# A change to a kernel

A Trainium2 kernel in raw Bass for eight cores. Each change is traced through the code before it is run; then its result is given, and at the end why.

## The inputs

From the reference program:

~~~python
D_MODEL = 1024
BATCH = 8
SEQ = 8192
DEPTH = 1
HEAD_DIM = 64
N_Q_HEADS = 8
N_KV_HEADS = 2
GQA_GROUP = N_Q_HEADS // N_KV_HEADS
D_ATTN = N_Q_HEADS * HEAD_DIM
D_KV = N_KV_HEADS * HEAD_DIM
D_CONV = D_MODEL - D_ATTN
D_MIX = D_ATTN + D_CONV
D_IN = D_ATTN + 2 * D_KV + 3 * D_CONV
WINDOW = 128
BLOCK = 128
CONV_WIDTH = 3
D_FF = 2816
ROPE_THETA = 10000.0
EPS = 1e-6
N_MOD = 6
def setup_inputs(seed: int = 0) -> dict:
    key = jax.random.key(seed)
    ks = jax.random.split(key, 20)
    f32 = jnp.float32
    nrm = lambda k, shape, scale: (jax.random.normal(k, shape, f32) * scale)
    gain = lambda k, shape: 1.0 + 0.05 * jax.random.normal(k, shape, f32)
    L = DEPTH
    return {
        "x": jax.random.normal(ks[0], (BATCH, SEQ, D_MODEL), f32),
        "c": jax.random.normal(ks[1], (BATCH, D_MODEL), f32),
        "positions": jnp.arange(SEQ, dtype=jnp.int32)[None, :]
                     + jax.random.randint(ks[2], (BATCH, 1), 0, 4096, dtype=jnp.int32),
        "ada_w": nrm(ks[3], (L, D_MODEL, N_MOD * D_MODEL), 0.5 * D_MODEL ** -0.5),
        "ada_b": nrm(ks[4], (L, N_MOD * D_MODEL), 0.02),
        "norm1_g": gain(ks[5], (L, D_MODEL)),
        "w_in": nrm(ks[6], (L, D_MODEL, D_IN), D_MODEL ** -0.5),
        "b_in": nrm(ks[7], (L, D_IN), 0.02),
        "conv_w": nrm(ks[8], (L, CONV_WIDTH, D_CONV), CONV_WIDTH ** -0.5),
        "attn_sinks": nrm(ks[9], (L, N_Q_HEADS), 0.5),
        "out_norm_attn_g": gain(ks[10], (L, D_ATTN)),
        "out_norm_conv_g": gain(ks[11], (L, D_CONV)),
        "w_o": nrm(ks[12], (L, D_MIX, D_MODEL), D_MIX ** -0.5),
        "norm2_g": gain(ks[13], (L, D_MODEL)),
        "w_up": nrm(ks[14], (L, D_MODEL, 2 * D_FF), D_MODEL ** -0.5),
        "ffn_conv_w": nrm(ks[15], (L, CONV_WIDTH, D_FF), CONV_WIDTH ** -0.5),
        "ffn_conv_b": nrm(ks[16], (L, D_FF), 0.02),
        "w_down": nrm(ks[17], (L, D_FF, D_MODEL), D_FF ** -0.5),
        "final_norm_g": gain(ks[18], (D_MODEL,)),
    }
~~~

## The kernel

This version passes the check below. Parts that the changes do not touch are left out, as marked.

~~~python
import math
from contextlib import ExitStack
import numpy as np
import concourse.bass as bass
import concourse.mybir as mybir
from concourse.bass_utils import run_bass_kernel_spmd
F32 = mybir.dt.float32
BF16 = mybir.dt.bfloat16
I32 = mybir.dt.int32
AF = mybir.ActivationFunctionType
ALU = mybir.AluOpType
D = 1024
DFF = 2816
NJ = DFF // 128
T = 512
EPS = 1e-6
C1 = 6.28125
C2 = 2 * math.pi - 6.28125
NWI = 2
NWU = 4
NA1 = 3
NWD = 8
DNB = 4
NSG = 4
A_KIND = ["q", "q", "q", "q", "k"] + ["xs", "gb", "gc"] * 4
DELTA = 0.10
MSPAN = 0.84
def staged(n, names, cost):
    for t in range(n + len(names) - 1):
        for s in range(len(names) - 1, -1, -1):
            if 0 <= t - s < n:
                yield names[s], t - s
        yield None, cost
def weight_units():
    yield from (("ada", v, kc) for v in (0, 1) for kc in range(8))
    yield from (("win", p, h) for p in range(9) for h in range(2))
    yield from (("ada", 2, kc) for kc in range(8))
    yield from (("wo", kc, 0) for kc in range(8))
    yield from (("ada", v, kc) for v in (3, 4, 5) for kc in range(8))
    yield from (("wup", j, h) for j in range(4) for h in range(2))
    for t in range(NJ):
        if 0 < t < NJ - 3:
            yield from (("wup", t + 3, h) for h in range(2))
        yield "wdn", t, 0
UNITS = list(weight_units())
def pieces(kind, i):
    for u, (k, p, _) in enumerate(UNITS):
        if k == kind and p == i:
            yield "st", u
def mixer_order(c):
    yield "rope_a", 0
    yield None, 2.0
# ... lines 53 to 101 left out
    for st in staged(4, ["sc", "pv", "anorm", "ayn", "atr", "aev"], 2.2):
        yield st
        if st[0] is None:
            yield from late[:2]
            late = late[2:]
    for st in staged(8, ["wo", "wo_ev"], 2.2):
        yield st
        if st[0] is None:
            yield from late[:2]
            late = late[2:]
    yield from late
    yield "sq2", 0
    yield None, 2.0
    yield "rstd2", 0
    yield None, 2.0
    for i in range(4):
        yield "xn2", i
        yield None, 1.2
    yield from staged(4, ["tr2", "ev2"], 2.2)
def ffn_order(c):
    for t in range(NJ + 3):
        if t >= 3:
            yield "mul", t - 3
        if t < NJ:
            yield "gate", t
        if t in (1, 2):
            yield "ldx", t - 1
        if 1 <= t < NJ + 1:
            yield "val", t - 1
            yield "conv", t - 1
        if 2 <= t < NJ + 2:
            yield "silu", t - 2
        if c == 0 and 0 < t < NJ - 3:
            yield from pieces("wup", t + 3)
        if c == 0 and t < NJ:
            yield from pieces("wdn", t)
        yield None, 3.6 if 0 < t < NJ else 1.8 if t <= NJ else 0.5
    for ph in range(2):
        for j in range(0, NJ, DNB):
            yield "dn", ph * NJ + j
            yield None, 1.1 * min(DNB, NJ - j)
        for tt in range(4):
            yield "dn_ev", ph * 4 + tt
            if tt % 2 == 1:
                yield None, 1.0
    yield "sq3", 0
    yield None, 1.0
    yield "rstd3", 0
    yield None, 1.0
    for hf in range(2):
        yield "fin", hf
        yield None, 1.0
def schedule(NCH):
    out = [(n, 0, i) for n, i in mixer_order(0) if n is not None]
    ffn = [(n, c, i) for c in range(NCH) for n, i in ffn_order(c)]
    mix = [(n, c, i) for c in range(1, NCH) for n, i in mixer_order(c)]
    TF = sum(i for n, i in ffn_order(0) if n is None)
    TM = sum(i for n, i in mixer_order(0) if n is None)
    tf = tm = 0.0
    fi = mi = 0
    started = 0
    while fi < len(ffn) or mi < len(mix):
        if mi < len(mix) and (fi >= len(ffn) or tm <= tf):
            n, c, i = mix[mi]
            if c != started:
                started = c
                tm = max(tm, c - 1 + DELTA)
                continue
            mi += 1
            if n is None:
                tm += i / TM * MSPAN
            else:
                out.append((n, c, i))
        else:
            n, c, i = ffn[fi]
            fi += 1
            if n is None:
                tf += i / TF
            else:
                out.append((n, c, i))
    return out
def score_tiles(c, qb):
    kbs = (["prev"] if c * 4 + qb > 0 else []) + ["cur"]
    return [(g, kb) for g in range(2) for kb in kbs]
# ... lines 186 to 188 left out
    def use(key, bank):
        uses[key] = (bank, count[bank])
        count[bank] += 1
# ... lines 192 to 212 left out
        elif n in ("atr", "wo"):
# ... lines 214 to 224 left out
def build_nc(S):
    NCH = S // T
# ... lines 227 to 229 left out
    def din(name, shape, dt=F32):
        return nc.dram_tensor(name, shape, dt, kind="ExternalInput").ap()
# ... lines 232 to 255 left out
    out_d = nc.dram_tensor("out", [S, D], F32, kind="ExternalOutput").ap()
    ws_bf = nc.dram_tensor("ws_bf", [9 + NJ, 128, 8 * 256], BF16, kind="Internal").ap()
    wdn_bf = nc.dram_tensor("wdn_bf", [DFF, D], BF16, kind="Internal").ap()
    with ExitStack() as stack:
        def sb(name, shape, dt=F32):
            return stack.enter_context(nc.sbuf_tensor("sb_" + name, shape, dt))
        def sem(name):
            return stack.enter_context(nc.semaphore(name))
        ps = [stack.enter_context(nc.psum_tensor(f"ps{i}", [128, 512], F32)) for i in range(8)]
        psb = [p[:].bitcast(BF16) for p in ps]
        xin = [sb(f"xin{i}", [128, 4, D]) for i in range(2)]
# ... lines 267 to 275 left out
        qkraw = sb("qkraw", [128, 5, T], BF16)
        qr = sb("qr", [128, 4, T], BF16)
        kz = [[sb(f"kz{s}{g}", [128, T], BF16) for g in range(2)] for s in range(2)]
        posi = sb("posi", [128, T], I32)
        cosT = sb("cosT", [128, T])
        sinT = sb("sinT", [128, T])
        t1 = sb("t1", [128, T])
        t2 = sb("t2", [128, T])
# ... lines 284 to 287 left out
        xn = [pT_all[:, 2 * i:2 * i + 2, :].rearrange("p a t -> p (a t)") for i in range(4)]
# ... lines 289 to 291 left out
        ub = [sb(f"ub{i}", [128, T + 2]) for i in range(2)]
        ucar = sb("ucar", [128, 4, 2])
        cbuf = [sb(f"cbuf{i}", [128, T]) for i in range(2)]
# ... lines 295 to 304 left out
        rs_y = sb("rs_y", [128, 24])
# ... lines 306 to 344 left out
        ps_free = [sem(f"ps{b}_free") for b in range(8)]
# ... lines 346 to 354 left out
        d_pos = sem("d_pos")
        d_wi = [sem(f"d_wsi{i}") for i in range(NWI)]
        d_wu = [sem(f"d_wsu{i}") for i in range(NWU)]
        d_wd = [sem(f"d_wdn{i}") for i in range(NWD)]
        s_ca = sem("act_ca")
        s_const = sem("dve_const")
        s_ada = sem("pe_ada_shift")
        s_castv = sem("dve_cast")
        s_castp = sem("pool_cast")
        s_mod = sem("dve_mod")
        s_rr = sem("dve_rr")
        s_trig = sem("act_trig")
        s_sq = sem("act_sq")
        s_sqa = sem("act_sq_attn")
        s_sq3 = sem("act_sq_final")
        s_xn = sem("dve_xn")
        s_c0 = sem("act_conv0")
        s_ysq = sem("act_ysq")
        s_qk = sem("dve_qk")
        s_ynb = sem("dve_ynb")
        s_car = sem("act_carry")
        s_fix = sem("pool_carry")
        s_fixc = sem("pool_fix")
        s_silu = sem("act_silu")
        s_wd = sem("pe_wdn")
        s_fin = sem("dve_fin")
        s_rstd = [sem(f"pool_rstd{w}") for w in range(3)]
        s_rsa = sem("pool_rstd_attn")
        v_seq = sem("dve_seq")
        a_seq = sem("act_seq")
        s_rcs = sem("pool_rstd_conv")
        p_seq = sem("pool_seq")
        def freed(key):
            b, n = uses[key]
            return ps_free[b], n + 1
        def filled(key):
            b, n = uses[key]
            return ps_full[b], n + 1
        def on_pool(u):
            return UNITS[u][0] in ("ada", "win", "wup")
        def cast(u):
            return (s_castp if on_pool(u) else s_castv), sum(on_pool(x) == on_pool(u) for x in range(u + 1))
        unit_no = {x: u for u, x in enumerate(UNITS)}
        def target(u):
            kind, p, h = UNITS[u]
            if kind == "ada":
                return adasb[p][:, h, :]
            if kind == "wo":
                return Wo_sb[:, p, :]
            if kind == "wdn":
                return wd_ob[p % 2][:]
            buf = wsi[p % NWI] if kind == "win" else wsu[p % NWU]
            return buf[:, 4 * h:4 * h + 4, :].rearrange("p k n -> p (k n)")
        def source(u):
            kind, p, h = UNITS[u]
            if kind == "ada":
                return adaw_d[h * 128:(h + 1) * 128, p * D:(p + 1) * D]
            if kind == "wo":
                return wo_d[p * 128:(p + 1) * 128, :]
            if kind == "wdn":
                return wdn_d[p * 128:(p + 1) * 128, :]
            return (winl_d if kind == "win" else wupl_d)[p, :, h * D:(h + 1) * D]
        def wait_target(e, u):
# ... lines 418 to 421 left out
            elif kind == "ada" and p == 4:
                e.wait_ge(*filled(("g", 0, 1)))
            elif kind == "wo":
                e.wait_ge(*filled(("modc", 0, 0)))
            elif kind == "win" and p >= NWI:
                e.wait_ge(*filled(("win", 0, 2 * (p - NWI) + 1)))
                e.wait_ge(d_swi[p % NWI], 16 * (p // NWI))
            elif kind == "wup" and p >= NWU:
                e.wait_ge(*filled(("val", 0, p - NWU)))
                e.wait_ge(d_swu[p % NWU], 16 * (p // NWU))
            elif kind == "wdn" and p >= 2:
                e.wait_ge(d_wdo[p % 2], 16 * (p // 2))
        def loads(k, first, n):
            return sum(x % n == k % n for x in range(first, k + 1))
        block = stack.enter_context(nc.Block())
        @block.tensor
        def _(e):
            def start_use(key):
                b, n = uses[key]
                if n > 0:
                    e.wait_ge(ps_free[b], n)
                return ps[b], psb[b], ps_full[b]
            e.wait_ge(s_const, 2)
            for n, c, i in order:
                sK = c % 2
                if n == "ada":
                    e.wait_ge(*cast(unit_no["ada", i, 6]))
# ... lines 449 to 453 left out
                                ins = e.matmul(p[:, :], lhsT=ca_rep[:, kc, :], rhs=adasb[i][:, kc, h * 512:(h + 1) * 512],
                                               start=kc == 0, stop=kc == 7)
                            ins.then_inc(full, 1)
                    else:
                        w = i // 3
                        if i % 3 == 0:
                            start_use(("modc", 0, w))
                        for oc in range(8):
                            col = (i % 3) * 8 + oc
                            for kc in range(8):
                                ins = e.matmul(ps[0][:, col:col + 1], lhsT=adasb[i][:, kc, oc * 128:(oc + 1) * 128],
                                               rhs=ca_bf[:, kc:kc + 1], start=kc == 0, stop=kc == 7)
                        ins.then_inc(s_ada if i % 3 == 0 else ps_full[0], 1)
                elif n in ("tr1", "tr2"):
                    if i == 0:
                        e.wait_ge(s_xn, 8 * c + (8 if n == "tr2" else 4))
                    _, pb, full = start_use((n, c, i))
                    for kc in (2 * i, 2 * i + 1):
                        for tt in range(4):
                            col = (kc % 2) * T + tt * 128
                            ins = e.transpose(pb[:, col:col + 128], xn[tt][:, kc * 128:(kc + 1) * 128], ident_b[:])
                    ins.then_inc(full, 1)
                elif n == "win":
                    k = c * 9 + min(i // 2, 8)
                    buf = wsi[k % NWI]
                    if i % 2 == 0 and i < 18:
                        if c == 0:
                            e.wait_ge(*cast(unit_no["win", k, 0]))
                            e.wait_ge(*cast(unit_no["win", k, 1]))
                        else:
                            e.wait_ge(d_wi[k % NWI], 16 * loads(k, 9, NWI))
# ... lines 485 to 504 left out
                elif n == "rope_mm":
                    e.wait_ge(*freed(("win", c, i)))
                    p, _, full = start_use((n, c, i))
                    e.matmul(p[:, :], lhsT=rperm_b[:], rhs=qkraw[:, i, :], start=True, stop=True).then_inc(full, 1)
                elif n == "sc":
                    if i == 0:
                        e.wait_ge(s_qk, 5 * (c + 1))
                    for k, (g, kb) in enumerate(score_tiles(c, i)):
                        if kb == "cur" or i > 0:
# ... lines 514 to 521 left out
                elif n == "pv":
                    tiles = score_tiles(c, i)
                    if i == 0:
                        e.wait_ge(*freed(("win", c, 20)))
                    for k in range(len(tiles)):
                        e.wait_ge(*freed(("sc", c, i * 4 + k)))
# ... lines 528 to 545 left out
                elif n == "wo":
                    tt, h = divmod(i, 2)
                    if i == 0:
                        e.wait_ge(*freed(("win", c, 16)))
                        if c == 0:
                            e.wait_ge(*cast(unit_no["wo", 7, 0]))
# ... lines 552 to 557 left out
                elif n in ("gate", "val"):
# ... lines 559 to 564 left out
                    if n == "gate" and i == 0:
                        for tt in range(4):
                            e.wait_ge(*freed(("tr2", c, tt)))
                    off = 0 if n == "gate" else 128
                    p, _, full = start_use((n, c, i))
# ... lines 570 to 592 left out
        def _(e):
# ... lines 594 to 597 left out
            for n, c, i in order:
                slot = c % 2
                if n == "trig":
                    e.wait_ge(s_rr, c + 1)
                    if c == 0:
                        e.wait_ge(s_const, 2)
                    e.activation(out=sinT[:], in_=rr[:], func=AF.Sin)
                    na += 1
                    e.activation(out=absr[:], in_=rr[:], func=AF.Abs).then_inc(a_seq, 1)
                    e.wait_ge(a_seq, na)
                    e.activation(out=cosT[:], in_=absr[:], func=AF.Sin, bias=halfpi[:, 0:1], scale=-1.0).then_inc(s_trig, 1)
                elif n == "sq1":
                    e.wait_ge(s_trig, c + 1)
                    for tt in range(4):
                        if tt % 2 == 0:
                            if c < 2:
                                e.wait_ge(d_xf[c][tt // 2], 16)
                            else:
                                e.wait_ge(d_x[slot][tt // 2], 16 * (c // 2))
                        if 8 * c + tt > 0:
                            e.wait_ge(s_sq, 8 * c + tt)
# ... lines 619 to 640 left out
                elif n in ("ev1", "ev2"):
# ... lines 642 to 645 left out
                    b, _ = uses[key]
                    e.wait_ge(*filled(key))
                    for kc in (2 * i, 2 * i + 1):
                        ins = e.activation(out=hT[:, kc, :], in_=psb[b][:, (kc % 2) * T:(kc % 2 + 1) * T],
                                           func=AF.Identity, bias=sh[:, kc:kc + 1], scale=ac[:, kc:kc + 1])
                    ins.then_inc(ps_free[b], 1)
                elif n == "win_ev" and i < 17:
                    key = ("win", c, i)
# ... lines 654 to 656 left out
                    if kind in ("q", "k"):
                        e.wait_ge(*filled(key))
                        e.activation(out=qkraw[:, i, :], in_=ps[b][:, :], func=AF.Identity,
                                     bias=bcol[:, i:i + 1]).then_inc(ps_free[b], 1)
                    elif kind == "xs":
                        e.wait_ge(*filled(key))
                        if cc >= 2:
                            e.wait_ge(*freed(("win", c, i - 5)))
                        e.activation(out=xs_sb[cc % 2][:], in_=ps[b][:, :], func=AF.Identity,
                                     bias=bcol[:, i:i + 1]).then_inc(ps_free[b], 1)
                    elif kind == "gb":
                        e.wait_ge(*freed(key))
                        e.activation(out=cbuf[cc % 2][:], in_=ub[cc % 2][:, 2:T + 2], func=AF.Copy,
                                     scale=cw[:, cc * 3 + 2:cc * 3 + 3]).then_inc(s_c0, 1)
                    else:
                        e.wait_ge(*freed(key))
                        e.activation(out=ysq[cc][:], in_=yT[:, 4 + cc, :], func=AF.Square).then_inc(s_ysq, 1)
                elif n == "sc":
                    for k in range(len(score_tiles(c, i))):
                        key = ("sc", c, i * 4 + k)
                        b, _ = uses[key]
                        e.wait_ge(*filled(key))
                        e.activation(out=pT[(i * 4 + k) % 8], in_=ps[b][:, :], func=AF.Exp,
                                     scale=0.125).then_inc(ps_free[b], 1)
                elif n == "anorm":
                    e.wait_ge(*freed(("pv", c, 2 * i + 1)))
# ... lines 683 to 687 left out
                elif n == "aev":
                    key = ("atr", c, i)
                    b, _ = uses[key]
                    e.wait_ge(*filled(key))
                    e.activation(out=yT[:, 0:4, i * 128:(i + 1) * 128],
                                 in_=psb[b][:, 0:512].rearrange("p (k t) -> p k t", k=4),
                                 func=AF.Copy).then_inc(ps_free[b], 1)
                elif n == "conv":
                    k = c * NJ + i
                    b, _ = uses[("gate", c, i)]
                    e.wait_ge(*filled(("gate", c, i)))
                    if k >= NA1:
                        e.wait_ge(*freed(("val", *divmod(k - NA1, NJ))))
# ... lines 701 to 704 left out
                    if c > 0 and i == 0:
                        e.wait_ge(s_fixc, 2 * c)
                    e.activation(out=gcar[:, i, :], in_=ps[b][:, T - 2:T], func=AF.Copy).then_inc(s_car, 1)
                elif n == "silu":
                    k = c * NJ + i
# ... lines 710 to 714 left out
        def _(e):
# ... lines 716 to 731 left out
            e.wait_ge(s_ca, 2)
            e.tensor_copy(out=ca_bf[:], in_=ca[:]).then_inc(s_const, 1)
            e.tensor_copy(out=ca_rep, in_=ca[:, :].unsqueeze(2).broadcast_to([128, 8, 128])).then_inc(s_const, 1)
            for n, c, i in order:
                slot = sK = c % 2
                if n == "st" and not on_pool(i):
                    kind, p, _ = UNITS[i]
                    wait_target(e, i)
                    if kind == "wo":
                        if p == 0:
                            e.wait_ge(*freed(("g", 0, 1)))
                        e.scalar_tensor_tensor(out=target(i), in0=stg[i % NSG][:], scalar=gcat[:, p:p + 1], in1=g_b[0],
                                               op0=ALU.mult, op1=ALU.mult).then_inc(s_castv, 1)
                    elif kind == "wdn":
                        if p == 0:
                            e.wait_ge(*freed(("g", 1, 1)))
                        e.tensor_tensor(out=target(i), in0=stg[i % NSG][:], in1=g_b[1], op=ALU.mult).then_inc(s_castv, 1)
                elif n == "gev":
                    e.wait_ge(*filled(("g", i, 0)))
                    e.wait_ge(*filled(("g", i, 1)))
                    for h in range(2):
                        b, _ = uses[("g", i, h)]
                        e.tensor_tensor(out=g_b[i][:, h * 512:(h + 1) * 512], in0=ps[b][:, :],
                                        in1=g_b[i][:, h * 512:(h + 1) * 512], op=ALU.add).then_inc(ps_free[b], 1)
                elif n == "mod":
                    k = 16 * i
                    ac, ng = ((a1c, n1g), (a2c, n2g))[i]
                    e.wait_ge(*filled(("modc", 0, i)))
                    e.tensor_tensor(out=modc[:, k:k + 16], in0=ps[0][:, 0:16], in1=adabc[:, k:k + 16],
                                    op=ALU.add).then_inc(ps_free[0], 1)
                    e.wait_ge(*freed(("modc", 0, i)))
                    e.scalar_tensor_tensor(out=ac[:], in0=modc[:, k + 8:k + 16], scalar=1.0, in1=ng[:],
                                           op0=ALU.add, op1=ALU.mult).then_inc(s_mod, 1)
                elif n == "rope_a":
                    e.wait_ge(d_pos, 16 * (c + 1))
                    if c > 0:
                        e.wait_ge(*freed(("wo", c - 1, 7)))
                    e.tensor_copy(out=kf[:], in_=posi[:]).then_inc(v_seq, 1)
                    e.wait_ge(v_seq, nv + 1)
                    e.tensor_scalar(out=ang[:], in0=kf[:], scalar1=invf[:, 0:1], scalar2=None, op0=ALU.mult).then_inc(v_seq, 1)
                    e.wait_ge(v_seq, nv + 2)
                    e.tensor_scalar(out=cosT[:], in0=ang[:], scalar1=1.0 / (2 * math.pi), scalar2=None,
                                    op0=ALU.mult).then_inc(v_seq, 1)
                    e.wait_ge(v_seq, nv + 3)
                    e.tensor_copy(out=posi[:], in_=cosT[:]).then_inc(v_seq, 1)
                    e.wait_ge(v_seq, nv + 4)
                    e.tensor_copy(out=kf[:], in_=posi[:]).then_inc(v_seq, 1)
                    nv += 5
                elif n == "rope_b":
                    e.wait_ge(v_seq, nv)
                    e.scalar_tensor_tensor(out=rr[:], in0=kf[:], scalar=-C1, in1=ang[:], op0=ALU.mult, op1=ALU.add).then_inc(v_seq, 1)
                    e.wait_ge(v_seq, nv + 1)
                    e.scalar_tensor_tensor(out=rr[:], in0=kf[:], scalar=-C2, in1=rr[:], op0=ALU.mult, op1=ALU.add).then_inc(v_seq, 1)
                    e.wait_ge(v_seq, nv + 2)
                    nv += 2
                    e.tensor_scalar(out=rr[:], in0=rr[:], scalar1=3.1415925, scalar2=-3.1415925, op0=ALU.min,
                                    op1=ALU.max).then_inc(s_rr, 1)
                elif n in ("xn1", "xn2"):
                    w = int(n == "xn2")
                    if i == 0:
                        e.wait_ge(s_rstd[w], c + 1)
                    if i == 0 and n == "xn1" and c > 0:
                        e.wait_ge(*filled(("tr2", c - 1, 3)))
                    e.tensor_scalar(out=xn[i], in0=xin[slot][:, i, :], scalar1=rs_y[:, 4 * w + i:4 * w + i + 1],
                                    scalar2=None, op0=ALU.mult).then_inc(s_xn, 1)
                elif n == "win_ev" and i >= 17:
                    key = ("win", c, i)
                    b, _ = uses[key]
                    e.wait_ge(*filled(key))
                    e.tensor_tensor(out=Vaug[sK][:, i - 17, :, 0:64], in0=ps[b][:, 0:128].rearrange("p (g d) -> p g d", g=2),
                                    in1=bv_b[:].rearrange("p (g d) -> p g d", g=2), op=ALU.add).then_inc(ps_free[b], 1)
                elif n == "win_ev" and A_KIND[i] == "gb":
                    key = ("win", c, i)
                    b, _ = uses[key]
                    cc = (i - 5) // 3
                    s2 = cc % 2
                    bc = bcol[:, i:i + 1]
                    e.wait_ge(v_seq, nv)
                    e.tensor_copy(out=ub[s2][:, 0:2], in_=ucar[:, cc, :])
                    e.wait_ge(*filled(key))
                    e.wait_ge(*freed(("win", c, i - 1)))
                    if 4 * c + cc >= 2:
                        e.wait_ge(s_c0, 4 * c + cc - 1)
                    e.scalar_tensor_tensor(out=ub[s2][:, 2:T + 2], in0=ps[b][:, :], scalar=bc, in1=xs_sb[s2][:],
                                           op0=ALU.add, op1=ALU.mult).then_inc(ps_free[b], 1)
                    e.wait_ge(*freed(key))
                    e.tensor_copy(out=ucar[:, cc, :], in_=ub[s2][:, T:T + 2])
                    e.wait_ge(s_c0, 4 * c + cc + 1)
                    e.scalar_tensor_tensor(out=cbuf[s2][:], in0=ub[s2][:, 1:T + 1], scalar=cw[:, cc * 3 + 1:cc * 3 + 2],
                                           in1=cbuf[s2][:], op0=ALU.mult, op1=ALU.add).then_inc(v_seq, 1)
                    e.wait_ge(v_seq, nv + 1)
                    e.scalar_tensor_tensor(out=cbuf[s2][:], in0=ub[s2][:, 0:T], scalar=cw[:, cc * 3:cc * 3 + 1],
                                           in1=cbuf[s2][:], op0=ALU.mult, op1=ALU.add).then_inc(v_seq, 1)
                    nv += 2
                elif n == "win_ev" and A_KIND[i] == "gc":
                    key = ("win", c, i)
                    b, _ = uses[key]
                    cc = (i - 5) // 3
                    e.wait_ge(v_seq, nv)
                    e.wait_ge(*filled(key))
                    e.scalar_tensor_tensor(out=yT[:, 4 + cc, :], in0=ps[b][:, :], scalar=bcol[:, i:i + 1],
                                           in1=cbuf[cc % 2][:], op0=ALU.add, op1=ALU.mult).then_inc(ps_free[b], 1)
                elif n == "rope_ev":
                    key = ("rope_mm", c, i)
                    b, _ = uses[key]
                    if i == 0:
                        e.wait_ge(s_trig, c + 1)
                    if 5 * c + i > 0:
                        e.wait_ge(s_qk, 5 * c + i)
                    e.wait_ge(*freed(("win", c, i)))
                    e.tensor_tensor(out=t1[:], in0=qkraw[:, i, :], in1=cosT[:], op=ALU.mult)
                    e.wait_ge(*filled(key))
                    e.tensor_tensor(out=t2[:], in0=ps[b][:, :], in1=sinT[:], op=ALU.mult).then_inc(ps_free[b], 1)
                    e.wait_ge(*freed(key))
                    if i < 4:
                        e.tensor_tensor(out=qr[:, i, :], in0=t1[:], in1=t2[:], op=ALU.add).then_inc(s_qk, 1)
                    else:
                        e.tensor_tensor(out=kz[sK][0][0:64, :], in0=t1[0:64, :], in1=t2[0:64, :], op=ALU.add)
                        e.tensor_tensor(out=kz[sK][1][64:128, :], in0=t1[64:128, :], in1=t2[64:128, :],
                                        op=ALU.add).then_inc(s_qk, 1)
                elif n == "css":
                    b, _ = uses[(n, c, 0)]
                    e.wait_ge(*filled((n, c, 0)))
                    e.tensor_scalar(out=rs_v[:, 16:20], in0=ps[b][:, 0:4], scalar1=EPS, scalar2=None,
                                    op0=ALU.add).then_inc(ps_free[b], 1)
                elif n == "anorm":
                    if 4 * c + i > 0:
                        e.wait_ge(s_sqa, 4 * c + i)
                    for g in range(2):
                        b, _ = uses[("pv", c, 2 * i + g)]
                        e.wait_ge(*filled(("pv", c, 2 * i + g)))
                        po = ps[b][:, 0:260].rearrange("p (h d) -> p h d", h=4)
                        ins = e.tensor_tensor(out=den[:, g * 4:(g + 1) * 4], in0=po[:, :, 64],
                                              in1=esink[:, g * 4:(g + 1) * 4], op=ALU.add)
                    ins.then_inc(v_seq, 1)
                    e.wait_ge(v_seq, nv + 1)
                    e.reciprocal(out=rec[:], in_=den[:]).then_inc(v_seq, 1)
                    e.wait_ge(v_seq, nv + 2)
                    nv += 2
                    if 4 * c + i > 0:
                        e.wait_ge(s_ynb, 4 * c + i)
                    for g in range(2):
                        b, _ = uses[("pv", c, 2 * i + g)]
                        po = ps[b][:, 0:260].rearrange("p (h d) -> p h d", h=4)
                        e.tensor_tensor(out=yat[:, g * 256:(g + 1) * 256].rearrange("p (h d) -> p h d", h=4),
                                        in0=po[:, :, 0:64],
                                        in1=rec[:, g * 4:(g + 1) * 4].unsqueeze(2).broadcast_to([128, 4, 64]),
                                        op=ALU.mult).then_inc(ps_free[b], 1)
                elif n == "ayn":
                    e.wait_ge(s_rsa, 4 * c + i + 1)
                    if i >= 2:
                        e.wait_ge(*filled(("atr", c, i - 2)))
                    if i == 0:
                        e.wait_ge(s_rcs, c + 1)
                    e.tensor_scalar(out=ynb[i % 2][:], in0=yat[:], scalar1=rs_y[:, 12 + i:13 + i],
                                    scalar2=rc_i[:, i:i + 1], op0=ALU.mult, op1=ALU.mult).then_inc(s_ynb, 1)
                elif n == "wo_ev":
                    tt, h = divmod(i, 2)
                    key = ("wo", c, i)
                    b, _ = uses[key]
                    e.wait_ge(*filled(key))
                    xc = xin[slot][:, tt, h * 512:(h + 1) * 512]
                    e.scalar_tensor_tensor(out=xc, in0=ps[b][:, :], scalar=rs_y[:, 16 + tt:17 + tt], in1=xc,
                                           op0=ALU.mult, op1=ALU.add).then_inc(ps_free[b], 1)
                elif n == "conv":
                    k = c * NJ + i
# ... lines 898 to 900 left out
                    e.scalar_tensor_tensor(out=a1[:, 1:T], in0=ps[b][:, 0:T - 1], scalar=fcw[:, i * 3 + 1:i * 3 + 2],
                                           in1=a1[:, 1:T], op0=ALU.mult, op1=ALU.add).then_inc(v_seq, 1)
                    nv += 1
                    e.wait_ge(v_seq, nv)
                    e.scalar_tensor_tensor(out=a1[:, 2:T], in0=ps[b][:, 0:T - 2], scalar=fcw[:, i * 3:i * 3 + 1],
                                           in1=a1[:, 2:T], op0=ALU.mult, op1=ALU.add).then_inc(ps_free[b], 1)
                elif n == "mul":
                    k = c * NJ + i
                    b, _ = uses[("val", c, i)]
                    e.wait_ge(s_silu, k + 1)
                    e.wait_ge(*filled(("val", c, i)))
                    e.tensor_tensor(out=fT[:, i, :], in0=a1b[k % NA1][:], in1=ps[b][:, :], op=ALU.mult).then_inc(ps_free[b], 1)
                elif n == "dn_ev":
                    ph, tt = divmod(i, 4)
                    e.wait_ge(*filled(("dn", c, i)))
                    xc = xin[slot][:, tt, ph * 512:(ph + 1) * 512]
                    e.tensor_tensor(out=xc, in0=xc, in1=ps[tt][:, :], op=ALU.add).then_inc(ps_free[tt], 1)
                elif n == "fin":
                    e.wait_ge(s_rstd[2], c + 1)
                    if c == 0 and i == 0:
                        e.wait_ge(d_gfin, 16)
                    for tt in (i * 2, i * 2 + 1):
                        e.scalar_tensor_tensor(out=xin[slot][:, tt, :], in0=xin[slot][:, tt, :], scalar=rs_y[:, 8 + tt:9 + tt],
                                               in1=gfin_b[:], op0=ALU.mult, op1=ALU.mult).then_inc(s_fin, 1)
        @block.gpsimd
        def _(e):
            np_ = 0
            def add_eps(cols, src, np_):
                e.tensor_scalar(out=rs_v[:, cols], in0=src, scalar1=EPS, scalar2=None, op0=ALU.add).then_inc(p_seq, 1)
                e.wait_ge(p_seq, np_ + 1)
                return np_ + 1
            def load_pos(c):
                e.dma_start(out=posi[:], in_=pos_d[0:1, c * T:(c + 1) * T].partition_broadcast(128)).then_inc(d_pos, 16)
            load_pos(0)
            e.wait_ge(s_const, 2)
            for n, c, i in order:
                if n == "st":
# ... lines 938 to 955 left out
                elif n == "conv":
                    k = c * NJ + i
                    if c > 0:
                        e.wait_ge(*freed(("gate", c, i)))
                        e.tensor_tensor(out=a1b[k % NA1][:, 0:2], in0=a1b[k % NA1][:, 0:2], in1=gfix[:, i, :],
                                        op=ALU.add).then_inc(s_fix, 1)
                elif n == "silu" and i == NJ - 1 and c + 1 < NCH:
                    w0, w1 = fcw3[:, :, 0:1], fcw3[:, :, 1:2]
                    e.wait_ge(s_car, (c + 1) * NJ)
                    if c > 0:
                        e.wait_ge(s_fix, c * NJ)
                    e.tensor_tensor(out=gfix[:, :, 1:2], in0=gcar[:, :, 1:2], in1=w0, op=ALU.mult)
                    e.tensor_tensor(out=gfix[:, :, 0:1], in0=gcar[:, :, 0:1], in1=w0, op=ALU.mult)
                    e.tensor_tensor(out=gtmp[:], in0=gcar[:, :, 1:2], in1=w1, op=ALU.mult).then_inc(s_fixc, 1)
                    e.wait_ge(s_fixc, 2 * c + 1)
                    e.tensor_tensor(out=gfix[:, :, 0:1], in0=gfix[:, :, 0:1], in1=gtmp[:], op=ALU.add).then_inc(s_fixc, 1)
                    e.wait_ge(s_fixc, 2 * c + 2)
                elif n in ("rstd1", "rstd2", "rstd3"):
                    w = int(n[-1]) - 1
                    if w < 2:
                        e.wait_ge(s_sq, 8 * c + 4 * w + 4)
                        if c > 0:
                            e.wait_ge(s_xn, 8 * (c - 1) + 4 * w + 4)
                    else:
                        e.wait_ge(s_sq3, 4 * (c + 1))
                        if c > 0:
                            e.wait_ge(s_fin, 4 * c)
                    np_ = add_eps(slice(4 * w, 4 * w + 4), stt_[:, 4 * w:4 * w + 4], np_)
                    e.tensor_tensor(out=rs_y[:, 4 * w:4 * w + 4], in0=rs_v[:, 4 * w:4 * w + 4], in1=expo[:, 0:4],
                                    op=ALU.pow).then_inc(s_rstd[w], 1)
                elif n == "rcs":
                    e.wait_ge(*freed(("css", c, 0)))
                    e.tensor_tensor(out=rs_y[:, 16:20], in0=rs_v[:, 16:20], in1=expo[:, 0:4], op=ALU.pow)
                    e.tensor_tensor(out=rc_i[:], in0=rs_v[:, 16:20], in1=expo[:, 4:8], op=ALU.pow).then_inc(s_rcs, 1)
                elif n == "ayn":
                    e.wait_ge(s_sqa, 4 * c + i + 1)
                    if c > 0:
                        e.wait_ge(s_ynb, 4 * (c - 1) + i + 1)
                    np_ = add_eps(slice(12 + i, 13 + i), stt_[:, 12 + i:13 + i], np_)
                    e.tensor_tensor(out=rs_y[:, 12 + i:13 + i], in0=rs_v[:, 12 + i:13 + i], in1=expo[:, 0:1],
                                    op=ALU.pow).then_inc(s_rsa, 1)
                elif n == "fin":
                    t0 = c * T + i * 256
                    e.wait_ge(s_fin, 4 * c + 2 * (i + 1))
                    e.dma_start(out=out_d[t0:t0 + 256, :].rearrange("(t p) d -> p t d", p=128),
                                in_=xin[c % 2][:, i * 2:(i + 1) * 2, :]).then_inc(d_out[c % 2][i], 16)
            for s in range(2):
                for h in range(2):
# ... lines 1004 to 1006 left out
        def _(e):
            def small(dst, src):
                e.dma_start(out=dst, in_=src).then_inc(d_small, 16)
# ... lines 1010 to 1026 left out
            def load_x(c, half):
                t0 = c * T + half * 256
                e.dma_start(out=xin[c][:, half * 2:half * 2 + 2, :],
                            in_=x_d[t0:t0 + 256, :].rearrange("(t p) d -> p t d", p=128)).then_inc(d_xf[c][half], 16)
            def load_stage(u):
                e.dma_start(out=stg[u % NSG][:], in_=source(u)).then_inc(d_stg[u % NSG], 16)
# ... lines 1033 to 1036 left out
            def load_wi(k):
                c, p = divmod(k, 9)
                if c == 1:
                    e.wait_ge(d_swi[p % NWI], 16 * (p // NWI + 1))
                c0, p0 = divmod(k - NWI, 9)
                if c0 == 0:
                    e.wait_ge(d_swi[p0 % NWI], 16 * (p0 // NWI + 1))
                e.wait_ge(*filled(("win", c0, 20 if p0 == 8 else 2 * p0 + 1)))
                e.dma_start(out=wsi[k % NWI][:], in_=ws_bf[p].rearrange("p (k n) -> p k n", k=8)).then_inc(d_wi[k % NWI], 16)
            def load_wu(k):
                c, j = divmod(k, NJ)
                if c == 1:
                    e.wait_ge(d_swu[j % NWU], 16 * (j // NWU + 1))
                c0, j0 = divmod(k - NWU, NJ)
                if c0 == 0:
                    e.wait_ge(d_swu[j0 % NWU], 16 * (j0 // NWU + 1))
                e.wait_ge(*filled(("val", c0, j0)))
                e.dma_start(out=wsu[k % NWU][:], in_=ws_bf[9 + j].rearrange("p (k n) -> p k n", k=8)).then_inc(d_wu[k % NWU], 16)
            def load_wd(k):
# ... lines 1056 to 1061 left out
                if k >= NWD:
# ... lines 1063 to 1065 left out
                    else:
                        e.wait_ge(*filled(("dn", cp0 // 2, cp0 % 2 * 4 + 3)))
                e.dma_start(out=wdn[k % NWD], in_=wdn_bf[j * 128:(j + 1) * 128, ph * 512:(ph + 1) * 512]
                            ).then_inc(d_wd[k % NWD], 16)
            issued = {"wi": 9, "wu": NJ, "wd": 0}
            for n, c, i in order:
# ... lines 1072 to 1078 left out
                elif n == "ada" and i == 5 and NCH > 1:
                    e.wait_ge(*filled(("g", 1, 1)))
                    for half in range(2):
                        load_x(1, half)
# ... lines 1083 to 1107 left out
def _host_consts():
# ... lines 1109 to 1121 left out
    invf = np.tile(inv, 4)[:, None].astype(np.float32)
    return ident, rperm, masks, invf
def _col(v):
    v = np.asarray(v, dtype=np.float32)
    return np.ascontiguousarray(v.reshape(-1, 128).T)
# ... lines 1127 to 1138 left out
    for cc in range(4):
# ... lines 1140 to 1185 left out
def run(x, c, positions, shared, n_cores, S):
    nc = build_nc(S)
    in_maps = []
    for b in range(n_cores):
        m = dict(shared)
        m["x"] = np.ascontiguousarray(np.asarray(x[b], np.float32))
        m["pos"] = np.ascontiguousarray(np.asarray(positions[b], np.int32)[None, :])
        m["ccol"] = _col(np.asarray(c[b], np.float32))
        in_maps.append(m)
    res = run_bass_kernel_spmd(nc, in_maps, core_ids=list(range(n_cores)))
    return np.stack([np.asarray(r["out"], np.float32) for r in res.results], axis=0), res
def kernel(x, c, positions, ada_w, ada_b, norm1_g, w_in, b_in, conv_w, attn_sinks, out_norm_attn_g, out_norm_conv_g,
           w_o, norm2_g, w_up, ffn_conv_w, ffn_conv_b, w_down, final_norm_g):
    x = np.asarray(x)
    B, S, _ = x.shape
    shared = _prep_shared(ada_w, ada_b, norm1_g, w_in, b_in, conv_w, attn_sinks, out_norm_attn_g, out_norm_conv_g, w_o,
                          norm2_g, w_up, ffn_conv_w, ffn_conv_b, w_down, final_norm_g)
    out, _ = run(x, np.asarray(c), np.asarray(positions), shared, B, S)
    return out.astype(np.float32)
~~~

## The check

Each version is built for the chip and then run in the instruction-level simulator with its race detector on. The run must end, and the outputs must be finite and agree with the reference within bounds. A version can fail by a data race, a semaphore race, a deadlock, NaN or inf, wrong values, a read of memory that it has not written, or a refusal by the build. The simulator fills memory that was never written with NaN and refuses most reads of bytes that still belong to an earlier tile.

## Change 1, to the kernel above

~~~diff
--- before.py
+++ after.py
@@ -119,9 +119,7 @@
         yield None, 1.2
     yield from staged(4, ["tr2", "ev2"], 2.2)
 def ffn_order(c):
-    for t in range(NJ + 3):
-        if t >= 3:
-            yield "mul", t - 3
+    for t in range(NJ + 2):
         if t < NJ:
             yield "gate", t
         if t in (1, 2):
@@ -131,6 +129,7 @@
             yield "conv", t - 1
         if 2 <= t < NJ + 2:
             yield "silu", t - 2
+            yield "mul", t - 2
         if c == 0 and 0 < t < NJ - 3:
             yield from pieces("wup", t + 3)
         if c == 0 and t < NJ:
@@ -156,7 +155,7 @@
     ffn = [(n, c, i) for c in range(NCH) for n, i in ffn_order(c)]
     mix = [(n, c, i) for c in range(1, NCH) for n, i in mixer_order(c)]
     TF = sum(i for n, i in ffn_order(0) if n is None)
-    TM = sum(i for n, i in mixer_order(0) if n is None)
+    TM = sum(i for n, i in mixer_order(1) if n is None)
     tf = tm = 0.0
     fi = mi = 0
     started = 0
@@ -367,7 +366,11 @@
         s_sq = sem("act_sq")
         s_sqa = sem("act_sq_attn")
         s_sq3 = sem("act_sq_final")
-        s_xn = sem("dve_xn")
+        s_xn = [sem("pool_xn1"), sem("dve_xn2")]
+        s_rt = sem("pool_rope")
+        s_kz0 = sem("pool_kz0")
+        s_uin = sem("pool_conv_in")
+        s_uout = sem("pool_conv_out")
         s_c0 = sem("act_conv0")
         s_ysq = sem("act_ysq")
         s_qk = sem("dve_qk")
@@ -466,7 +469,7 @@
                         ins.then_inc(s_ada if i % 3 == 0 else ps_full[0], 1)
                 elif n in ("tr1", "tr2"):
                     if i == 0:
-                        e.wait_ge(s_xn, 8 * c + (8 if n == "tr2" else 4))
+                        e.wait_ge(s_xn[n == "tr2"], 4 * (c + 1))
                     _, pb, full = start_use((n, c, i))
                     for kc in (2 * i, 2 * i + 1):
                         for tt in range(4):
@@ -766,6 +769,7 @@
                     e.wait_ge(d_pos, 16 * (c + 1))
                     if c > 0:
                         e.wait_ge(*freed(("wo", c - 1, 7)))
+                        e.wait_ge(s_qk, 5 * c)
                     e.tensor_copy(out=kf[:], in_=posi[:]).then_inc(v_seq, 1)
                     e.wait_ge(v_seq, nv + 1)
                     e.tensor_scalar(out=ang[:], in0=kf[:], scalar1=invf[:, 0:1], scalar2=None, op0=ALU.mult).then_inc(v_seq, 1)
@@ -786,14 +790,11 @@
                     nv += 2
                     e.tensor_scalar(out=rr[:], in0=rr[:], scalar1=3.1415925, scalar2=-3.1415925, op0=ALU.min,
                                     op1=ALU.max).then_inc(s_rr, 1)
-                elif n in ("xn1", "xn2"):
-                    w = int(n == "xn2")
+                elif n == "xn2":
                     if i == 0:
-                        e.wait_ge(s_rstd[w], c + 1)
-                    if i == 0 and n == "xn1" and c > 0:
-                        e.wait_ge(*filled(("tr2", c - 1, 3)))
-                    e.tensor_scalar(out=xn[i], in0=xin[slot][:, i, :], scalar1=rs_y[:, 4 * w + i:4 * w + i + 1],
-                                    scalar2=None, op0=ALU.mult).then_inc(s_xn, 1)
+                        e.wait_ge(s_rstd[1], c + 1)
+                    e.tensor_scalar(out=xn[i], in0=xin[slot][:, i, :], scalar1=rs_y[:, 4 + i:5 + i],
+                                    scalar2=None, op0=ALU.mult).then_inc(s_xn[1], 1)
                 elif n == "win_ev" and i >= 17:
                     key = ("win", c, i)
                     b, _ = uses[key]
@@ -806,16 +807,15 @@
                     cc = (i - 5) // 3
                     s2 = cc % 2
                     bc = bcol[:, i:i + 1]
-                    e.wait_ge(v_seq, nv)
-                    e.tensor_copy(out=ub[s2][:, 0:2], in_=ucar[:, cc, :])
                     e.wait_ge(*filled(key))
                     e.wait_ge(*freed(("win", c, i - 1)))
                     if 4 * c + cc >= 2:
                         e.wait_ge(s_c0, 4 * c + cc - 1)
+                        e.wait_ge(s_uout, 4 * c + cc - 1)
+                    e.wait_ge(v_seq, nv)
                     e.scalar_tensor_tensor(out=ub[s2][:, 2:T + 2], in0=ps[b][:, :], scalar=bc, in1=xs_sb[s2][:],
                                            op0=ALU.add, op1=ALU.mult).then_inc(ps_free[b], 1)
-                    e.wait_ge(*freed(key))
-                    e.tensor_copy(out=ucar[:, cc, :], in_=ub[s2][:, T:T + 2])
+                    e.wait_ge(s_uin, 4 * c + cc + 1)
                     e.wait_ge(s_c0, 4 * c + cc + 1)
                     e.scalar_tensor_tensor(out=cbuf[s2][:], in0=ub[s2][:, 1:T + 1], scalar=cw[:, cc * 3 + 1:cc * 3 + 2],
                                            in1=cbuf[s2][:], op0=ALU.mult, op1=ALU.add).then_inc(v_seq, 1)
@@ -836,19 +836,11 @@
                     b, _ = uses[key]
                     if i == 0:
                         e.wait_ge(s_trig, c + 1)
-                    if 5 * c + i > 0:
-                        e.wait_ge(s_qk, 5 * c + i)
-                    e.wait_ge(*freed(("win", c, i)))
-                    e.tensor_tensor(out=t1[:], in0=qkraw[:, i, :], in1=cosT[:], op=ALU.mult)
                     e.wait_ge(*filled(key))
-                    e.tensor_tensor(out=t2[:], in0=ps[b][:, :], in1=sinT[:], op=ALU.mult).then_inc(ps_free[b], 1)
-                    e.wait_ge(*freed(key))
-                    if i < 4:
-                        e.tensor_tensor(out=qr[:, i, :], in0=t1[:], in1=t2[:], op=ALU.add).then_inc(s_qk, 1)
-                    else:
-                        e.tensor_tensor(out=kz[sK][0][0:64, :], in0=t1[0:64, :], in1=t2[0:64, :], op=ALU.add)
-                        e.tensor_tensor(out=kz[sK][1][64:128, :], in0=t1[64:128, :], in1=t2[64:128, :],
-                                        op=ALU.add).then_inc(s_qk, 1)
+                    if i >= 2:
+                        e.wait_ge(s_qk, 5 * c + i - 1)
+                    e.tensor_tensor(out=(t2 if i % 2 == 0 else cbuf[0])[:], in0=ps[b][:, :], in1=sinT[:],
+                                    op=ALU.mult).then_inc(ps_free[b], 1)
                 elif n == "css":
                     b, _ = uses[(n, c, 0)]
                     e.wait_ge(*filled((n, c, 0)))
@@ -970,12 +962,54 @@
                     e.wait_ge(s_fixc, 2 * c + 1)
                     e.tensor_tensor(out=gfix[:, :, 0:1], in0=gfix[:, :, 0:1], in1=gtmp[:], op=ALU.add).then_inc(s_fixc, 1)
                     e.wait_ge(s_fixc, 2 * c + 2)
+                elif n == "xn1":
+                    if i == 0:
+                        e.wait_ge(s_rstd[0], c + 1)
+                        if c > 0:
+                            e.wait_ge(*filled(("tr2", c - 1, 3)))
+                    e.tensor_scalar(out=xn[i], in0=xin[c % 2][:, i, :], scalar1=rs_y[:, i:i + 1],
+                                    scalar2=None, op0=ALU.mult).then_inc(s_xn[0], 1)
+                elif n == "win_ev" and i < 17 and A_KIND[i] == "gb":
+                    cc = (i - 5) // 3
+                    s2 = cc % 2
+                    if cc >= 2:
+                        e.wait_ge(*freed(("win", c, i - 5)))
+                    elif c > 0:
+                        e.wait_ge(*freed(("win", c - 1, i + 7)))
+                    if 4 * c + cc >= 4:
+                        e.wait_ge(s_uout, 4 * c + cc - 3)
+                    else:
+                        e.wait_ge(s_const, 2)
+                    e.tensor_copy(out=ub[s2][:, 0:2], in_=ucar[:, cc, :]).then_inc(s_uin, 1)
+                    e.wait_ge(*freed(("win", c, i)))
+                    e.wait_ge(s_uin, 4 * c + cc + 1)
+                    e.tensor_copy(out=ucar[:, cc, :], in_=ub[s2][:, T:T + 2]).then_inc(s_uout, 1)
+                elif n == "rope_ev":
+                    ta, tb = (t1, t2) if i % 2 == 0 else (cbuf[1], cbuf[0])
+                    if i == 0:
+                        e.wait_ge(s_trig, c + 1)
+                        e.wait_ge(*freed(("win", c, 16)))
+                    e.wait_ge(*freed(("win", c, i)))
+                    if i >= 2:
+                        e.wait_ge(s_qk, 5 * c + i - 1)
+                    e.tensor_tensor(out=ta[:], in0=qkraw[:, i, :], in1=cosT[:], op=ALU.mult).then_inc(s_rt, 1)
+                    e.wait_ge(s_rt, 5 * c + i + 1)
+                    e.wait_ge(*freed(("rope_mm", c, i)))
+                    if i < 4:
+                        e.tensor_tensor(out=qr[:, i, :], in0=ta[:], in1=tb[:], op=ALU.add).then_inc(s_qk, 1)
+                    else:
+                        e.tensor_tensor(out=kz[c % 2][0][0:64, :], in0=ta[0:64, :], in1=tb[0:64, :],
+                                        op=ALU.add).then_inc(s_kz0, 1)
+                        e.wait_ge(s_kz0, c + 1)
+                        e.tensor_tensor(out=kz[c % 2][1][64:128, :], in0=ta[64:128, :], in1=tb[64:128, :],
+                                        op=ALU.add).then_inc(s_qk, 1)
+                        e.wait_ge(s_qk, 5 * c + 5)
                 elif n in ("rstd1", "rstd2", "rstd3"):
                     w = int(n[-1]) - 1
                     if w < 2:
                         e.wait_ge(s_sq, 8 * c + 4 * w + 4)
                         if c > 0:
-                            e.wait_ge(s_xn, 8 * (c - 1) + 4 * w + 4)
+                            e.wait_ge(s_xn[w], 4 * c)
                     else:
                         e.wait_ge(s_sq3, 4 * (c + 1))
                         if c > 0:
~~~

### Trace

1. Hunks in order.
- `ffn_order`: the loop shrinks to `NJ + 2`, and `mul t-2` follows `silu t-2`. This touches the order of `fT`, `a1b` and the val banks.
- `schedule`: `TM` is summed from `mixer_order(1)`.
- Semaphores: `s_xn` becomes a list of two. `s_rt`, `s_kz0`, `s_uin` and `s_uout` are new.
- PE `tr1/tr2`: waits `s_xn[...]` at `4 * (c + 1)`.
- DVE `rope_a`: adds a wait on `s_qk` at `5 * c`.
- DVE `xn`: only `xn2` stays.
- DVE `gb`: the carry copies on `ub`, `ucar` go.
- DVE `rope_ev`: only the sinT product stays, into `t2` or `cbuf[0]`.
- Pool gains `xn1`, the `gb` carry copies, and the rest of `rope_ev`. `rstd` waits `s_xn[w]`.

2. `mul`. Before, iteration t opened with mul t-3. Now iteration t-1 closes with it, ahead only of the pieces and the time mark. At t=2 the pair is silu 0, mul 0; at t=12, silu 10, mul 10; the last is t=23, silu 21, mul 21. All 22 appear. Could DVE wait on something later in the order? `e.wait_ge(s_silu, k + 1)` is met by the silu just before it, and `filled(("val", c, i))` by the val of iteration t-1. For ACT, `freed(("val", *divmod(k - NA1, NJ)))` at conv t-1 needs mul t-4, which is earlier. The down products still come after mul 21.

3. `TM`. Does each mixer still precede its own FFN? For chunk c, `tm` starts at c-1+0.10 and ends near c-1+0.94 if the marks of chunk c sum as those of chunk 1. FFN c-1 runs `tf` to c, so mixer c is emitted first. `mixer_order` and `psum_uses` are partly left out; bank numbers are recomputed from `order` and cannot be checked here. `ldx` falls at t=1 and 2, roughly 0.01 to 0.05 into a chunk, before 0.10.

4. `s_xn` split. Pool adds 4 to `s_xn[0]` per chunk and DVE 4 to `s_xn[1]`. For c=0 PE waits 4; for c=3 it waits 16. `rstd1` and `rstd2` wait `4 * c`, all uses of the previous chunk. Each list entry has one incrementing engine. The printed lines hold no old use.

5. `xn1` on Pool. It reads `xin[c % 2]` and `rs_y[:, i]`, both SBUF, so Pool is legal. Who orders the x load? `s_rstd[0]` follows `s_sq`, and ACT waited the load before squaring. `xn` shares bytes with `pT_all`: `filled(("tr2", c - 1, 3))` puts Pool after the last PE reads, because matmuls complete in program order as the Trainium skill's TensorE page states. Later writers: ACT's `pT` follows filled score banks, hence tr1; DVE `xn2` follows `s_rstd[1]`. DVE `wo_ev` rewriting `xin` follows PE wo, hence tr1 and `s_xn[0]`. The waits deleted from DVE are thereby recovered.

6. Carry copies, indices. gb is i=6, 9, 12, 15 for cc=0..3; gc is 7, 10, 13, 16. Before writing `ub[s2][:, 0:2]`, Pool waits `i-5`: 12 gives 7 (gc 0), 15 gives 10 (gc 1). For c>0, `i+7`: 6 gives 13 (gc 2), 9 gives 16 (gc 3). Those are the previous users of the slot, and gc itself waits `v_seq`, behind both DVE reads of `ub`. For c=0, cc<2 there is no earlier reader.

7. `ucar`. At c=1, cc=0 the wait is `s_uout` 1, set by copy number 0; at c=2, cc=3 it is 8, the eighth copy. In chunk 0 `s_const` is waited; where `ucar` is first zeroed lies in lines left out. The copy back waits `freed(("win", c, i))` and `s_uin` at `4 * c + cc + 1`, so DVE's body and Pool's own read are finished.

8. DVE `gb`. The body write waits `s_uout` 4c+cc-1, which is copy-out number 4c+cc-2, Pool's last reader of the slot; `s_c0` covers ACT equally. The deleted `freed(key)` guarded DVE's read of its own `ub` write. Is that lost? ACT increments `s_c0` only after `freed(key)`, and DVE waits `s_c0` at 4c+cc+1 before reading. Pool's two columns are covered by `s_uin` 4c+cc+1. Pool's first copy needs nothing from this DVE step, so no cycle forms.

9. `rope_ev`, buffers. Pool: i=0 t1, i=1 `cbuf[1]`, i=2 t1, i=3 `cbuf[1]`, i=4 t1. DVE: t2, `cbuf[0]`, t2, `cbuf[0]`, t2. For i=2 both wait `s_qk` 5c+1, set by the add of i=0; for i=4, 5c+3, the add of i=2. Before the add Pool waits `s_rt` 5c+i+1 for its product and `freed(("rope_mm", c, i))`, which DVE sets as its product completes.

10. `cbuf` as scratch: does conv data still live there? Pool waits `freed(("win", c, 16))`, gc 3, which last read `cbuf[1]`. DVE's `cbuf[0]` was last read by gc 2 on DVE itself; ACT waited `freed(("win", c, 13))` for it before the `s_c0` step of gb 3, for which DVE waits. This needs rope_ev after win_ev 16 in `order`; were it before, DVE at i=2 would wait for Pool, which waits for DVE. Those lines of `mixer_order` are left out, so no fault can be claimed. Next chunk: ACT's gb step writes `cbuf` only after DVE's gb, which follows `rope_a`'s wait on `s_qk` 5(c+1).

11. Other rope operands. `cosT`, now read by Pool, is overwritten in `rope_a` only after `s_qk`. `sinT` is rewritten after `s_rr`, later on DVE. `qkraw` is overwritten by ACT: its `sq1` waits `s_trig`, which follows `s_rr` and so `rope_a`'s wait, hence all Pool reads. `qr` and `kz` against PE's old score reads: `freed(("rope_mm", c, i))` implies PE reached this chunk's rope_mm, past earlier scores. The kz halves pair partitions 0:64 with 0:64 and 64:128 with 64:128, and `s_qk` rises once, after `s_kz0`. PE's count of 5(c+1) agrees.

12. Operands: Pool reads no PSUM in any new line. The carry copies read back lanes of the same partitions, and waits separate each dependent Pool pair. No buffer is added, and four semaphores net by the names shown.

13. Weighing: no printed line gives a fault. The riskiest new access is `cbuf` as rope scratch, closed by `e.wait_ge(*freed(("win", c, 16)))` on Pool and `e.wait_ge(s_qk, 5 * c)` in `rope_a`; the unseen order of rope_ev and win_ev 16 is the remaining doubt, with deadlock as its consequence. The forecast is a pass.

Verdict before the run: it passes the check (chance of passing: 80 in 100).

### Result

The version passed the check. It also gave the right result on a Trainium2 chip.

## Why change 1 passed

A near version failed with a data race:

~~~text
RaceCondition: Serialization hazard (Pool instruction with Q7 core 0 reading SBUF partitions 64-79 then Pool instruction with Q7 core 4 reading SBUF partitions 64-79): the earlier instruction is Pool instruction #82 and engine Pool is only synchronized with Pool instructions through #80 when the current instruction issues; two Q7 cores both reading, or both writing, the same 16 SBUF partitions at the same time can corrupt data and hang the Pool engine (seen on trn2 hardware). Make the Pool engine wait for the earlier instruction's completion before it issues the current one.
Earlier instruction:
[cut]
~~~

From that version to this one:

~~~diff
--- before.py
+++ after.py
@@ -369,4 +369,5 @@
         s_xn = [sem("pool_xn1"), sem("dve_xn2")]
         s_rt = sem("pool_rope")
+        s_kz0 = sem("pool_kz0")
         s_uin = sem("pool_conv_in")
         s_uout = sem("pool_conv_out")
@@ -998,7 +999,10 @@
                         e.tensor_tensor(out=qr[:, i, :], in0=ta[:], in1=tb[:], op=ALU.add).then_inc(s_qk, 1)
                     else:
-                        e.tensor_tensor(out=kz[c % 2][0][0:64, :], in0=ta[0:64, :], in1=tb[0:64, :], op=ALU.add)
+                        e.tensor_tensor(out=kz[c % 2][0][0:64, :], in0=ta[0:64, :], in1=tb[0:64, :],
+                                        op=ALU.add).then_inc(s_kz0, 1)
+                        e.wait_ge(s_kz0, c + 1)
                         e.tensor_tensor(out=kz[c % 2][1][64:128, :], in0=ta[64:128, :], in1=tb[64:128, :],
                                         op=ALU.add).then_inc(s_qk, 1)
+                        e.wait_ge(s_qk, 5 * c + 5)
                 elif n in ("rstd1", "rstd2", "rstd3"):
                     w = int(n[-1]) - 1
~~~

The place most likely to break is Pool's last rope step, i = 4. The second `kz` add reads and writes partitions 64:128. Pool's cores are counted from the operand's start partition, so its core 0 works on 64-79. A full-width Pool instruction, such as the adds and products on `ta`, puts core 4 there.

The skill's GPSIMD page adds that consecutive Pool instructions are no barrier between cores.

In the near version the branch ends at the 64:128 add, with no wait for it to finish. The message has core 0 first, core 4 second, with Pool synchronized only through #80. Core 0 on 64-79 means an operand that starts at partition 64, and among the printed Pool lines only that add has one. The product two instructions before it, which fits #80, is the last that Pool waited for. So #82 is that add; the later instruction has core 4 on 64-79, as a full-width one does, and the cut message does not name it.

`e.wait_ge(s_qk, 5 * c + 5)` closes it: only Pool raises `s_qk`, the fifth time in each chunk by this add. On the other side, `e.wait_ge(s_rt, 5 * c + i + 1)` already finishes the full-width product before the halves.

The `s_kz0` wait separates 0:64 from 64:128, which share no partitions. That it is needed is not shown; no version that lacks only this wait is shown. Before the change these adds ran on DVE.

The trace in hindsight. The forecast was right, but no step reached the core hazard. Step 11 saw that "`s_qk` rises once, after `s_kz0`" and took the waits for ordering data; the trailing wait on `s_qk` went unexamined. Step 12 was content with "waits separate each dependent Pool pair", though this pair need not be dependent: two reads suffice.

Step 12 is false in "four semaphores net": `s_xn` goes from one to two and four names are new, so five.

Steps 3, 7 and 10 rest in part on left-out lines. The pass settles, for the simulated run, the rope order after `win_ev` 16, the bank assignment and the first contents of `ucar`.

To carry over. When work moves to Pool with an operand starting at partition 64, map cores from that start and check for a completion wait between it and each full-width neighbour, before and after, even where no data passes.
